# Half-unit loading, splitting and projection of the second dense weight unit at kernel start

A Trainium2 kernel in raw Bass, reviewed for correctness before it was run.

## The reference

~~~python
import math
import jax, jax.numpy as jnp
from jax import lax
import numpy as np
D_MODEL = 1024
BATCH = 1
SEQ = 256
DEPTH = 2
CHUNK = 64
Q_BLOCK = 128
HEAD_DIM = 64
A_HEADS = 8
A_KV_HEADS = 2
A_WINDOW = 128
A_WINDOW_CHUNKS = A_WINDOW // CHUNK
B_HEADS = 8
FORGET_BIAS_INIT = 2.0
C_HEADS = D_MODEL // (2 * HEAD_DIM)
A_Q = A_HEADS * HEAD_DIM
A_KV = A_KV_HEADS * HEAD_DIM
B_W = B_HEADS * HEAD_DIM
EVEN_IN = A_Q + 2 * A_KV + 3 * B_W + B_HEADS
EVEN_MIX = A_Q + B_W
C_QK = 2 * C_HEADS * HEAD_DIM
C_V = C_HEADS * 2 * HEAD_DIM
ODD_IN = 2 * C_QK + C_V
D_FF = 2816
N_EXPERTS = 8
TOP_K = 2
D_FF_EXPERT = 3584
MOE_BLOCK = 256
N_EVEN = (DEPTH + 1) // 2
N_ODD = DEPTH // 2
ALPHA = (2.0 * DEPTH) ** 0.25
BETA = (8.0 * DEPTH) ** -0.25
LN_EPS = 1e-5
RMS_EPS = 1e-5
NEG_INF = -1e30
kernel_name = "hybrid_swa_fox_diffattn_moe_deepnorm"
def layer_norm(x, g, b):
    xf = x.astype(jnp.float32)
    mu = jnp.mean(xf, axis=-1, keepdims=True)
    var = jnp.mean(jnp.square(xf - mu), axis=-1, keepdims=True)
    return ((xf - mu) * lax.rsqrt(var + LN_EPS) * g + b).astype(x.dtype)
def alibi_slopes(n):
    return jnp.asarray(2.0 ** (-8.0 * np.arange(1, n + 1) / n), dtype=jnp.float32)
def swiglu(x, w_gate, w_up, w_down):
    return jnp.dot(jax.nn.silu(jnp.dot(x, w_gate)) * jnp.dot(x, w_up), w_down)
def sliding_window_sink_attention(q, k, v, sinks, slopes):
    bsz, seq, n_heads, dh = q.shape
    n_kv = k.shape[2]
    grp = n_heads // n_kv
    n_chunks = seq // CHUNK
    lead = (A_WINDOW_CHUNKS - 1) * CHUNK
    band = A_WINDOW_CHUNKS * CHUNK
    qc = q.reshape(bsz, n_chunks, CHUNK, n_kv, grp, dh)
    pad = ((0, 0), (lead, 0), (0, 0), (0, 0))
    kc = jnp.pad(k, pad).reshape(bsz, n_chunks + A_WINDOW_CHUNKS - 1, CHUNK, n_kv, dh)
    vc = jnp.pad(v, pad).reshape(bsz, n_chunks + A_WINDOW_CHUNKS - 1, CHUNK, n_kv, dh)
    kb = jnp.concatenate([kc[:, j:j + n_chunks] for j in range(A_WINDOW_CHUNKS)], axis=2)
    vb = jnp.concatenate([vc[:, j:j + n_chunks] for j in range(A_WINDOW_CHUNKS)], axis=2)
    s = jnp.einsum('bcikgd,bcjkd->bckgij', qc, kb).astype(jnp.float32) * (dh ** -0.5)
    qi = jnp.arange(CHUNK)[:, None]
    kj = jnp.arange(band)[None, :]
    dist = jnp.abs(qi - kj + lead).astype(jnp.float32)
    s = s - slopes.reshape(n_kv, grp, 1, 1) * dist
    key_pos = jnp.arange(n_chunks)[:, None] * CHUNK + jnp.arange(band)[None, :] - lead
    valid = (key_pos >= 0)[None, :, None, None, None, :]
    s = jnp.where(valid, s, NEG_INF)
    sink = sinks.astype(jnp.float32).reshape(1, 1, n_kv, grp, 1, 1)
    m = jnp.maximum(jnp.max(s, axis=-1, keepdims=True), sink)
    p = jnp.exp(s - m)
    probs = p / (jnp.sum(p, axis=-1, keepdims=True) + jnp.exp(sink - m))
    o = jnp.einsum('bckgij,bcjkd->bcikgd', probs.astype(v.dtype), vb)
    return o.reshape(bsz, seq, n_heads * dh)
def forgetting_attention(q, k, v, log_f):
    bsz, seq, n_heads, dh = q.shape
    cum = jnp.cumsum(log_f.astype(jnp.float32), axis=1).transpose(0, 2, 1)
    outs = []
    for blk in range(seq // Q_BLOCK):
        lo, hi = blk * Q_BLOCK, (blk + 1) * Q_BLOCK
        s = jnp.einsum('bihd,bjhd->bhij', q[:, lo:hi], k[:, :hi]).astype(jnp.float32) * (dh ** -0.5)
        s = s + cum[:, :, lo:hi, None] - cum[:, :, None, :hi]
        causal = jnp.arange(lo, hi)[:, None] >= jnp.arange(hi)[None, :]
        s = jnp.where(causal, s, NEG_INF)
        p = jax.nn.softmax(s, axis=-1)
        outs.append(jnp.einsum('bhij,bjhd->bihd', p.astype(v.dtype), v[:, :hi]))
    return jnp.concatenate(outs, axis=1).reshape(bsz, seq, n_heads * dh)
def differential_attention(q, k, v, lam, slopes):
    bsz, seq, _, n_heads, dh = q.shape
    outs = []
    for blk in range(seq // Q_BLOCK):
        lo, hi = blk * Q_BLOCK, (blk + 1) * Q_BLOCK
        s = jnp.einsum('biphd,bjphd->bphij', q[:, lo:hi], k[:, :hi]).astype(jnp.float32) * (dh ** -0.5)
        tpos = jnp.arange(lo, hi)[:, None]
        spos = jnp.arange(hi)[None, :]
        dist = jnp.abs(tpos - spos).astype(jnp.float32)
        s = s - slopes[:, None, None] * dist
        mask = (spos // CHUNK) <= (tpos // CHUNK)
        s = jnp.where(mask, s, NEG_INF)
        p = jax.nn.softmax(s, axis=-1)
        a = p[:, 0] - lam * p[:, 1]
        outs.append(jnp.einsum('bhij,bjhd->bihd', a.astype(v.dtype), v[:, :hi]))
    return jnp.concatenate(outs, axis=1)
def even_mixer(x, w_in, b_forget, sinks, w_out):
    bsz, seq, _ = x.shape
    h = jnp.dot(x, w_in)
    cuts = [A_Q, A_Q + A_KV, A_Q + 2 * A_KV, A_Q + 2 * A_KV + B_W,
            A_Q + 2 * A_KV + 2 * B_W, A_Q + 2 * A_KV + 3 * B_W]
    qa, ka, va, qb, kb, vb, fb = jnp.split(h, cuts, axis=-1)
    qa = qa.reshape(bsz, seq, A_HEADS, HEAD_DIM)
    ka = ka.reshape(bsz, seq, A_KV_HEADS, HEAD_DIM)
    va = va.reshape(bsz, seq, A_KV_HEADS, HEAD_DIM)
    qb = qb.reshape(bsz, seq, B_HEADS, HEAD_DIM)
    kb = kb.reshape(bsz, seq, B_HEADS, HEAD_DIM)
    vb = vb.reshape(bsz, seq, B_HEADS, HEAD_DIM)
    log_f = jax.nn.log_sigmoid((fb + b_forget).astype(jnp.float32))
    oa = sliding_window_sink_attention(qa, ka, va, sinks, alibi_slopes(A_HEADS))
    ob = forgetting_attention(qb, kb, vb, log_f)
    return jnp.dot(jnp.concatenate([oa, ob], axis=-1), w_out)
def odd_mixer(x, w_in, lq1, lk1, lq2, lk2, subln_g, w_out, lambda_init):
    bsz, seq, _ = x.shape
    h = jnp.dot(x, w_in)
    q, k, v = jnp.split(h, [C_QK, 2 * C_QK], axis=-1)
    q = q.reshape(bsz, seq, 2, C_HEADS, HEAD_DIM)
    k = k.reshape(bsz, seq, 2, C_HEADS, HEAD_DIM)
    v = v.reshape(bsz, seq, C_HEADS, 2 * HEAD_DIM)
    lam = (jnp.exp(jnp.sum(lq1.astype(jnp.float32) * lk1.astype(jnp.float32)))
           - jnp.exp(jnp.sum(lq2.astype(jnp.float32) * lk2.astype(jnp.float32))) + lambda_init)
    o = differential_attention(q, k, v, lam, alibi_slopes(C_HEADS)).astype(jnp.float32)
    o = o * lax.rsqrt(jnp.mean(jnp.square(o), axis=-1, keepdims=True) + RMS_EPS)
    o = (o * subln_g * (1.0 - lambda_init)).astype(x.dtype)
    return jnp.dot(o.reshape(bsz, seq, C_HEADS * 2 * HEAD_DIM), w_out)
def moe_swiglu(x, w_router, w_gate, w_up, w_down):
    bsz, seq, d = x.shape
    xt = x.reshape(-1, d)
    n_tok = xt.shape[0]
    n_assign = n_tok * TOP_K
    logits = jnp.dot(xt, w_router).astype(jnp.float32)
    top_logit, top_e = lax.top_k(logits, TOP_K)
    gate = jax.nn.softmax(top_logit, axis=-1)
    flat_e = top_e.reshape(-1).astype(jnp.int32)
    flat_tok = jnp.arange(n_assign, dtype=jnp.int32) // TOP_K
    order = jnp.argsort(flat_e)
    sorted_e = flat_e[order]
    sorted_tok = flat_tok[order]
    sorted_gate = gate.reshape(-1)[order]
    counts = jnp.bincount(flat_e, length=N_EXPERTS).astype(jnp.int32)
    padded_counts = ((counts + MOE_BLOCK - 1) // MOE_BLOCK) * MOE_BLOCK
    padded_end = jnp.cumsum(padded_counts)
    padded_start = padded_end - padded_counts
    start = jnp.cumsum(counts) - counts
    rank = jnp.arange(n_assign, dtype=jnp.int32) - start[sorted_e]
    dest = padded_start[sorted_e] + rank
    n_rows = n_assign + N_EXPERTS * MOE_BLOCK
    n_blocks = n_rows // MOE_BLOCK
    row_tok = jnp.zeros((n_rows,), jnp.int32).at[dest].set(sorted_tok)
    row_w = jnp.zeros((n_rows,), jnp.float32).at[dest].set(sorted_gate)
    block_e = jnp.minimum(
        jnp.searchsorted(padded_end, jnp.arange(n_blocks, dtype=jnp.int32) * MOE_BLOCK, side='right'),
        N_EXPERTS - 1).astype(jnp.int32)
    x_rows = xt[row_tok].reshape(n_blocks, MOE_BLOCK, d)
    def expert_block(args):
        xb, e = args
        return swiglu(xb, w_gate[e], w_up[e], w_down[e])
    y_rows = lax.map(expert_block, (x_rows, block_e)).reshape(n_rows, d)
    y_rows = y_rows * row_w[:, None].astype(y_rows.dtype)
    out = jax.ops.segment_sum(y_rows, row_tok, num_segments=n_tok)
    return out.reshape(bsz, seq, d)
def setup_inputs(seed: int = 0) -> dict:
    key = jax.random.key(seed)
    ks = iter(jax.random.split(key, 32))
    def nrm(shape, scale):
        return scale * jax.random.normal(next(ks), shape, jnp.float32)
    D = D_MODEL
    return {
        "x": nrm((BATCH, SEQ, D), 1.0),
        "e_w_in": nrm((N_EVEN, D, EVEN_IN), D ** -0.5),
        "e_b_forget": FORGET_BIAS_INIT + nrm((N_EVEN, B_HEADS), 0.1),
        "e_sinks": nrm((N_EVEN, A_HEADS), 0.5),
        "e_w_out": nrm((N_EVEN, EVEN_MIX, D), BETA * EVEN_MIX ** -0.5),
        "e_ln1_g": 1.0 + nrm((N_EVEN, D), 0.02),
        "e_ln1_b": nrm((N_EVEN, D), 0.02),
        "e_w_gate": nrm((N_EVEN, D, D_FF), D ** -0.5),
        "e_w_up": nrm((N_EVEN, D, D_FF), D ** -0.5),
        "e_w_down": nrm((N_EVEN, D_FF, D), BETA * D_FF ** -0.5),
        "e_ln2_g": 1.0 + nrm((N_EVEN, D), 0.02),
        "e_ln2_b": nrm((N_EVEN, D), 0.02),
        "o_w_in": nrm((N_ODD, D, ODD_IN), D ** -0.5),
        "o_lambda_q1": nrm((N_ODD, HEAD_DIM), 0.1),
        "o_lambda_k1": nrm((N_ODD, HEAD_DIM), 0.1),
        "o_lambda_q2": nrm((N_ODD, HEAD_DIM), 0.1),
        "o_lambda_k2": nrm((N_ODD, HEAD_DIM), 0.1),
        "o_subln_g": 1.0 + nrm((N_ODD, 2 * HEAD_DIM), 0.02),
        "o_w_out": nrm((N_ODD, C_V, D), BETA * C_V ** -0.5),
        "o_ln1_g": 1.0 + nrm((N_ODD, D), 0.02),
        "o_ln1_b": nrm((N_ODD, D), 0.02),
        "o_w_router": nrm((N_ODD, D, N_EXPERTS), D ** -0.5),
        "o_w_gate": nrm((N_ODD, N_EXPERTS, D, D_FF_EXPERT), D ** -0.5),
        "o_w_up": nrm((N_ODD, N_EXPERTS, D, D_FF_EXPERT), D ** -0.5),
        "o_w_down": nrm((N_ODD, N_EXPERTS, D_FF_EXPERT, D), BETA * D_FF_EXPERT ** -0.5),
        "o_ln2_g": 1.0 + nrm((N_ODD, D), 0.02),
        "o_ln2_b": nrm((N_ODD, D), 0.02),
    }
def reference(x, e_w_in, e_b_forget, e_sinks, e_w_out, e_ln1_g, e_ln1_b,
              e_w_gate, e_w_up, e_w_down, e_ln2_g, e_ln2_b,
              o_w_in, o_lambda_q1, o_lambda_k1, o_lambda_q2, o_lambda_k2, o_subln_g,
              o_w_out, o_ln1_g, o_ln1_b, o_w_router, o_w_gate, o_w_up, o_w_down,
              o_ln2_g, o_ln2_b):
    for layer in range(DEPTH):
        if layer % 2 == 0:
            i = layer // 2
            mix = even_mixer(x, e_w_in[i], e_b_forget[i], e_sinks[i], e_w_out[i])
            x = layer_norm(ALPHA * x + mix, e_ln1_g[i], e_ln1_b[i])
            ffn = swiglu(x, e_w_gate[i], e_w_up[i], e_w_down[i])
            x = layer_norm(ALPHA * x + ffn, e_ln2_g[i], e_ln2_b[i])
        else:
            i = layer // 2
            lambda_init = 0.8 - 0.6 * math.exp(-0.3 * layer)
            mix = odd_mixer(x, o_w_in[i], o_lambda_q1[i], o_lambda_k1[i], o_lambda_q2[i],
                            o_lambda_k2[i], o_subln_g[i], o_w_out[i], lambda_init)
            x = layer_norm(ALPHA * x + mix, o_ln1_g[i], o_ln1_b[i])
            ffn = moe_swiglu(x, o_w_router[i], o_w_gate[i], o_w_up[i], o_w_down[i])
            x = layer_norm(ALPHA * x + ffn, o_ln2_g[i], o_ln2_b[i])
    return x
_drawn_inputs = setup_inputs
def setup_inputs(seed=0):
    import zlib
    import numpy as np
    out = dict(_drawn_inputs(seed))
    spreads = {}
    factors = {'e_b_forget': 64.0,
     'e_sinks': 8.0,
     'o_lambda_q1': 3.264,
     'o_lambda_k1': 5.007,
     'o_lambda_q2': 3.233,
     'o_lambda_k2': 4.407,
     'o_subln_g': 7.521,
     'o_ln2_g': 7.793,
     'o_ln2_b': 7.844}
    for name, (base, spread) in spreads.items():
        noise = np.random.default_rng([zlib.crc32(name.encode()), seed]).standard_normal(out[name].shape)
        drawn = base * np.exp(spread * noise) if base else spread * noise
        out[name] = __import__('jax').numpy.asarray(drawn.astype(out[name].dtype))
    for name, factor in factors.items():
        out[name] = (out[name] * factor).astype(out[name].dtype)
    return out
~~~

## The kernel before

This version passed the check below.

Parts that the change does not touch are left out, as marked.

~~~python
from contextlib import ExitStack
import numpy as np
import concourse.bass as bass
from concourse import mybir
ALU = mybir.AluOpType
ACT = mybir.ActivationFunctionType
AX_X = mybir.AxisListType.X
F32 = mybir.dt.float32
F32R = mybir.dt.float32r
I32 = mybir.dt.int32
P = 128
D = 1024
TOK = 256
TB = TOK // P
KT = D // P
CHUNK = 64
DH = 64
HEADS = 8
A_Q, A_KV, B_W = 512, 128, 512
D_FF = 2816
N_EXP = 8
D_FFE = 3584
ALPHA = 4.0 ** 0.25
EPS = 1e-5
LAMBDA_INIT = 0.8 - 0.6 * float(np.exp(-0.3))
BIG = 3.0e38
UNIT = 2048
FC = D_FF // 256
EC = D_FFE // 512
U_IN_E, U_OUT, U_FFN, U_IN_O = 10, 4, 3 * FC, 12
K_OUT_E = U_IN_E
K_FFN = K_OUT_E + U_OUT
K_IN_O = K_FFN + U_FFN
K_OUT_O = K_IN_O + U_IN_O
N_DENSE = K_OUT_O + U_OUT
PER_EXP = 6 * EC
SPLIT_AHEAD = 3
N_MOE = N_EXP * PER_EXP
N_PASS1 = N_MOE + SPLIT_AHEAD
DENSE_SLOTS = 7
SLOTS = 14
assert N_DENSE % DENSE_SLOTS == 0 and PER_EXP % SLOTS == 0
assert N_DENSE % SPLIT_AHEAD == 0 and PER_EXP % SPLIT_AHEAD == 0
FFN_ORDER = []
# ... lines 45 to 47 left out
EXP_ORDER = []
# ... lines 49 to 53 left out
C_ID, C_TRI, C_QS, C_IOTA, C_REV, C_TOK, C_END = 0, 128, 384, 388, 516, 524, 526
BIAS_W = 384
B_A, B_B, B_C, B_END = 0, 384, 768, 1152
GROUPS = [("A", 0, 0), ("A", 1, 0), ("B", 0, 0), ("B", 1, 0),
          ("C", 0, 0), ("C", 0, 1), ("C", 1, 0), ("C", 1, 1)]
TR_BEFORE = [0]
for _kind, _qblk, _map in GROUPS:
    TR_BEFORE.append(TR_BEFORE[-1] + (2 * (_qblk + 1) if _kind != "C" or _map == 1 else 0))
WARM_START, WARM_FIRST, WARM_NORM, WARM_HEADS = 9, 7, 12, 2
WARM_ROUTE = (8, 8, 4, 3, 8)
# ... lines 64 to 78 left out
LAST_SLOT = moe_slot(N_MOE - SLOTS)[0]
TAIL_BANKS = (7, 4, 0, 2)
PICK_AT = (26, 29, 32, 35)
ROWS_AT = (0, 2, 4, 6, 8, 10, 12)
def trunk(nc, x_in, w_dense, w_moe, cst, bias_cst, vec_rows, sinks, b_forget, lam_rows, subln, w_router, out):
    with ExitStack() as ctx:
        def sb(name, shape, dt=F32):
            return ctx.enter_context(nc.sbuf_tensor(name, shape, dt))
        def sem(name):
            return ctx.enter_context(nc.semaphore(name))
# ... lines 89 to 121 left out
        cum_rows = nc.dram_tensor("cum_rows", (8, TOK), F32, kind="Internal").ap()
        pick_row = mx[:, 0, 0:2 * TB].bitcast(I32)
        pick_gate = rec[:, 0, 0:2 * TB]
        y_rows = nc.dram_tensor("y_rows", (N_EXP * P, D), F32, kind="Internal").ap()
        x_rows = nc.dram_tensor("x_rows", (TOK, D), F32, kind="Internal").ap()
# ... lines 127 to 136 left out
        S = [extra[:, 6144 + 2048 * i:8192 + 2048 * i].rearrange("p (h n) -> p h n", h=8) for i in range(2)]
# ... lines 138 to 140 left out
        PT = 2 * PT2 + [None, PT2[0], None, PT2[1]]
# ... lines 142 to 152 left out
        picked = [spare[:, D * i:D * i + D] for i in range(3)] + [y]
        xo = raw[:, (LAST_SLOT + 1) * UNIT:(LAST_SLOT + 2) * UNIT].rearrange("p (t n) -> p t n", t=TB)
        bias = work[:, 0:B_END]
        wr_raw = extra[:, 5712:5776].rearrange("p (k n) -> p k n", n=8)
        sub_g = work[:, B_END:B_END + 128]
        lam_in = extra[:, 5520:5712].rearrange("p (i n) -> p i n", n=DH)
        lam_in2 = biasb[:, 0, 0:DH]
        ohot = work[:, 1024:1280].rearrange("p (t s) -> p t s", t=TB)
        def out_half(t, nn):
            return t[:, 4 - 4 * nn:8 - 4 * nn, P:TOK]
        def expert_hidden(c, f):
            if c < EC - 1:
                return hth[:, f * P:(f + 1) * P], htl[:, f * P:(f + 1) * P]
            return xth[:, f, P:TOK], xtl[:, f, P:TOK]
        def expert_hidden_all(c):
            if c < EC - 1:
                return [t[:, :].rearrange("p (k n) -> p k n", k=4) for t in (hth, htl)]
            return [t[:, 0:4, P:TOK] for t in (xth, xtl)]
        def out_bank(nn):
            return ps[5 + nn][:, :].rearrange("p (k n) -> p k n", k=4)
        rt = [spare[:, 16 * i:16 * i + 16].rearrange("p (t n) -> p t n", t=TB) for i in range(16)]
        r1 = [spare[:, 256 + 2 * i:258 + 2 * i] for i in range(9)]
        ident = con[:, C_ID:C_ID + 128]
        tri = con[:, C_TRI:C_TRI + 128]
        ones = con[:, C_TRI + 128:C_TRI + 256]
        iota = con[:, C_IOTA:C_IOTA + 128]
        revidx = con[:, C_REV:C_REV + 8]
        ps = [ctx.enter_context(nc.psum_tensor(f"ps{i}", [P, 512], F32)) for i in range(8)]
        loaded = [sem(f"loaded{i}") for i in range(SLOTS)]
        first_in = sem("first_half_unit_in")
        first_hi = sem("first_half_unit_hi_ready")
        first_lo = sem("first_half_unit_lo_ready")
        c_in = sem("consts_in")
        x_here = [sem(f"x_block{tb}_in") for tb in range(TB)]
        small_in = sem("small_rows_in")
        tables_in = sem("bias_and_router_in")
        gb_in = sem("gain_bias_in")
        hi_rdy = sem("hi_ready")
        lo_rdy = sem("lo_ready")
        w_used = sem("w_used")
        src_rdy = sem("src_ready")
        x_half = sem("x_first_half_ready")
        y_left = sem("branch_sum_left_halves_ready")
        xt_ps = sem("xt_in_psum")
        xth_rdy = sem("xth_ready")
        xtl_rdy = sem("xtl_ready")
        in_ev = sem("proj_evacuated")
        s_ps = sem("scores_in_psum")
        s_max = sem("scores_biased")
        neg_rdy = sem("negmax_ready")
        e_rdy = sem("exp_ready")
        snk_exp = sem("sink_exp_ready")
        tr_ps = sem("probs_t_in_psum")
        pt_ev = sem("probs_t_ready")
        o_ps = sem("attn_out_in_psum")
        o_ev = sem("attn_out_ready")
        fg_v = sem("forget_vector")
        fg_s = sem("forget_scalar")
        cum_ps = sem("cum_in_psum")
# ... lines 212 to 273 left out
        OUT_BANKS = [(0,), (1,), (2,), (3,), None, (0, 1), None, (2, 3)]
# ... lines 275 to 280 left out
        BETWEEN = [{4: [("scores", 0, 4)], 5: [("turn", 0, 0), ("scores", 1, 0)],
# ... lines 282 to 284 left out
                    9: [("turn", 5, 0), ("scores", 6, 0)], 10: [("scores", 7, 0)],
                    11: [("values", 5, 12), ("turn", 7, 0)]}]
        def heads_in_psum(qblk):
            return [ps[OUT_BANKS[5 + 2 * qblk][h // 4]][:, (h % 4) * P:(h % 4) * P + P] for h in range(8)]
        VALUE_ORDER = (0, 1, 2, 3, 5, 7)
        SCORE_ORDER = (0, 2, 1, 3, 4, 6, 5, 7)
        def score_at(h):
            return ps[2 * (h % 2) + h // 4], (h // 2 % 2) * 256
        def unit(t, j):
            return t[:, j % SPLIT_AHEAD, :]
        def as_cols(t, j):
            return unit(t, j).rearrange("p (k n) -> p k n", k=KT)
        def as_rows(t, j):
            return unit(t, j).rearrange("p (k n) -> p k n", k=2)
        def as_half(t, j):
            return unit(t, j).rearrange("p (k n) -> p k n", k=4)
        def yb(tb, n):
            return ps[4 + 2 * tb + n]
        block = ctx.enter_context(nc.Block())
        @block.sync
        def _(sp):
            def load(src, s):
                sp.dma_start(raw[:, s * UNIT:(s + 1) * UNIT], src).then_inc(loaded[s], 16)
            sp.dma_start(x[:, 0, :], x_in[0, 0:P, :]).then_inc(x_here[0], 16)
            sp.dma_start(raw[:, 0:UNIT // 2], w_dense[0][:, 0:UNIT // 2]).then_inc(first_in, 16)
            sp.dma_start(x[:, 1, :], x_in[0, P:2 * P, :]).then_inc(x_here[1], 16)
            sp.dma_start(raw[:, UNIT // 2:UNIT], w_dense[0][:, UNIT // 2:UNIT]).then_inc(loaded[0], 16)
            for k in range(1, N_DENSE):
                if k >= DENSE_SLOTS:
                    sp.wait_ge(lo_rdy, k - DENSE_SLOTS + 1)
                load(w_dense[k], dense_slot(k)[0])
            for m in range(SLOTS):
                if m < DENSE_SLOTS - 1:
                    sp.wait_ge(o_ps, 6)
                elif m == DENSE_SLOTS - 1:
                    for tb in range(TB):
                        sp.wait_ge(src_rdy, 7 + tb)
                        sp.dma_start(x_rows[tb * P:(tb + 1) * P, :], x[:, tb, :]).then_inc(xr_out, 16)
                else:
                    sp.wait_ge(lo_rdy, N_DENSE + m - 2 * DENSE_SLOTS + 1)
                load(w_moe[m], moe_slot(m)[0])
            with sp.Fori(0, N_EXP - 1) as e:
                for j in range(PER_EXP):
                    if j == 4:
                        sp.wait_ge(ye_rdy, e * 2 + 1)
                        sp.dma_start(y_rows[bass.ds(e * P, P), :], y).then_inc(y_out, 16)
                    sp.wait_ge(lo_rdy, e * PER_EXP + (N_DENSE + j + 1))
                    load(w_moe[e * PER_EXP + (SLOTS + j)], moe_slot(SLOTS + j)[0])
            for m in range(SLOTS + (N_EXP - 1) * PER_EXP, N_MOE):
                if m == SLOTS + (N_EXP - 1) * PER_EXP + 4:
                    sp.wait_ge(ye_rdy, (N_EXP - 1) * 2 + 1)
                    sp.dma_start(y_rows[(N_EXP - 1) * P:N_EXP * P, :], y).then_inc(y_out, 16)
                sp.wait_ge(lo_rdy, N_DENSE + m - SLOTS + 1)
                load(w_moe[m], moe_slot(m)[0])
            def store(n):
                for tb in range(TB):
                    for c, done, before in ((slice(0, 512), x_half, 6), (slice(512, D), src_rdy, 8)):
                        sp.wait_ge(done, before + 2 * n + tb + 1)
                        sp.dma_start(out[0, tb * P:(tb + 1) * P, c], xo[:, tb, c]).then_inc(stored, 16)
            sp.wait_ge(flag_rdy, 1)
            more = sp.value_load(flag[0:1, 0:1], min_val=0, max_val=1)
            store(0)
            with sp.If(more > 0):
                sp.wait_ge(stored, 64)
                for m in range(SLOTS):
                    load(w_moe[m], moe_slot(m)[0])
                with sp.Fori(N_EXP, 2 * N_EXP - 1) as e:
                    for j in range(PER_EXP):
                        sp.wait_ge(lo_rdy, e * PER_EXP + (N_DENSE + j + 1))
                        load(w_moe[(e - N_EXP) * PER_EXP + (SLOTS + j)], moe_slot(SLOTS + j)[0])
                for m in range(SLOTS + (N_EXP - 1) * PER_EXP, N_PASS1):
                    sp.wait_ge(lo_rdy, N_DENSE + N_MOE + m - SLOTS + 1)
                    load(w_moe[m], moe_slot(m)[0])
                store(1)
                sp.wait_ge(stored, 128)
            with sp.Else():
                sp.wait_ge(stored, 64)
        @block.gpsimd
        def _(pool):
# ... lines 364 to 367 left out
            pool.dma_start(sub_g, subln.partition_broadcast(P)).then_inc(small_in, 16)
            pool.wait_ge(loaded[1], 16)
            pool.dma_start(bias, bias_cst).then_inc(tables_in, 16)
            pool.dma_start(wr_raw, w_router).then_inc(tables_in, 16)
# ... lines 372 to 378 left out
            def gather_rows(n):
                pool.wait_ge(ix_rdy, n)
                pool.wait_ge(ga_ps, n)
                pool.indirect_dma_start(out=xg, out_offset=None, in_=x_rows[:, :],
                                        in_offset=bass.IndirectOffsetOnAxis(ap=slot_tok[:, 0:1], axis=0),
                                        bounds_check=TOK - 1, oob_is_err=False).then_inc(ga_in, 16)
            pool.wait_ge(s_max, 8 * len(GROUPS))
            pool.memset(y, 0.0).then_inc(ye_rdy, 1)
# ... lines 387 to 392 left out
            for i in range(2 * TB):
                pool.indirect_dma_start(out=picked[i], out_offset=None, in_=y_rows[:, :],
                                        in_offset=bass.IndirectOffsetOnAxis(ap=pick_row[:, i:i + 1], axis=0),
                                        bounds_check=N_EXP * P - 1, oob_is_err=False).then_inc(pick_in, 16)
            pool.wait_ge(lo_rdy, N_DENSE + N_MOE - SLOTS + 1)
            pool.dma_start(gb_last, vec_rows[3].partition_broadcast(P)).then_inc(gb_in, 16)
            pool.wait_ge(flag_rdy, 1)
            more = pool.value_load(flag[0:1, 0:1], min_val=0, max_val=1)
            with pool.If(more > 0):
                for n in range(N_EXP, 2 * N_EXP + 1):
                    gather_rows(n)
                pool.wait_ge(lo_rdy, N_DENSE + N_MOE + N_PASS1)
                pool.dma_start(gb_last, vec_rows[3].partition_broadcast(P)).then_inc(gb_in, 16)
            with pool.Else():
                pool.nop()
        @block.tensor
        def _(pe):
            mm = pe.matmul
            def three(o, lh, ll, rh, rl, start, stop):
                mm(o, lh, rh, start=start, stop=False)
                mm(o, lh, rl, start=False, stop=False)
                return mm(o, ll, rh, start=False, stop=stop)
            def keep_warm(n, bank, tile=ident):
                for _ in range(n):
                    mm(ps[bank][:, 0:P], tile, tile, start=True, stop=True)
            def turn(t, tiles=range(4), wait=True):
                src = acc if t in (1, 4) else x
                for j in tiles:
# ... lines 421 to 438 left out
                if wait:
                    turned(t, tiles[-1])
            def turned(t, i):
                pe.wait_ge(xth_rdy, 4 * t + i + 1)
                pe.wait_ge(xtl_rdy, 4 * t + i + 1)
            def to_rows(k, bank):
                h, l = as_cols(whi, k), as_cols(wlo, k)
                for b in range(2):
                    for kt in range(KT):
                        c = slice(b * P, b * P + P)
                        r = three(ps[bank][:, b * TOK:(b + 1) * TOK], h[:, kt, c], l[:, kt, c],
                                  xth[:, kt, :], xtl[:, kt, :], kt == 0, kt == KT - 1)
                return r
            def to_rows_wide(k, bank):
                h, l = as_cols(whi, k), as_cols(wlo, k)
                for b in range(2):
                    for kt in range(KT):
                        c = slice(b * P, b * P + P)
                        mm(ps[bank + b][:, :], h[:, kt, c], xt[:, kt, :, :], start=kt == 0, stop=False)
                        r = mm(ps[bank + b][:, 0:TOK], l[:, kt, c], xth[:, kt, :], start=False, stop=kt == KT - 1)
                return r
            def to_cols(k, bank, n, blocks=range(TB)):
                h, l = as_cols(whi, k), as_cols(wlo, k)
                for tb in blocks:
                    for kt in range(KT):
                        t = slice(tb * P, tb * P + P)
                        r = three(ps[bank][:, tb * 256:tb * 256 + n], xth[:, kt, t], xtl[:, kt, t],
                                  h[:, kt, 0:n], l[:, kt, 0:n], kt == 0, kt == KT - 1)
                return r
            def first_cols():
                h, l = as_cols(whi, 0), as_cols(wlo, 0)
                pe.wait_ge(first_lo, 1)
                for half in range(2):
                    if half == 1:
                        pe.wait_ge(lo_rdy, 1)
                    for tb in range(TB):
                        if half == 0 and tb == 1:
                            turn(0, (2, 3))
                        for kt in range(4 * half, 4 * half + 4):
                            t = slice(tb * P, tb * P + P)
                            r = three(ps[4][:, tb * 256:tb * 256 + 256], xth[:, kt, t], xtl[:, kt, t],
                                      h[:, kt, :], l[:, kt, :], tb == 0 and kt == 0, tb == 1 and kt == KT - 1)
                return r
            def project(k0, kinds):
                g = 0 if k0 == 0 else 4
                seen = 0 if k0 == 0 else U_IN_E
                for i, width in enumerate(kinds):
                    k = k0 + i
                    if i >= 2:
                        pe.wait_ge(in_ev, seen + i - 1)
                    if k:
                        pe.wait_ge(lo_rdy, k + 1)
                    r = first_cols() if k == 0 else to_cols(k, 4 + i % 2, width) if width else to_rows(k, 4 + i % 2)
                    r.then_inc(w_used, 1)
                    if k == 3:
                        cumulate()
                    for what, j, n in BETWEEN[g // 4].get(i, ()):
                        if n:
                            pe.wait_ge(in_ev, seen + n)
                        if what == "scores":
                            scores(j)
                        if what == "turn":
                            turn_probs(j)
                        if what == "values":
                            values(j)
            def scores(g):
                kind, qblk, mp = GROUPS[g]
                nk = P * (qblk + 1)
                q_cols = slice(qblk * P, qblk * P + P)
                if g in (2, 4):
                    pe.wait_ge(o_ev, g)
                elif g:
                    pe.wait_ge(s_max, 8 * g)
                for h in SCORE_ORDER:
                    rows = slice(64 * (h % 2), 64 * (h % 2) + 64)
                    if kind == "A":
                        q, kk = qa[rows, h // 2, q_cols], ka[rows, int(h // 4 != h % 2), 0:nk]
                    elif kind == "B":
                        q, kk = qb[rows, h // 2, q_cols], kb[rows, h // 2, 0:nk]
                    else:
# ... lines 519 to 524 left out
            def cumulate():
# ... lines 526 to 531 left out
                mm(o[:, P:TOK], logf[:, 0, :], ones, start=True, stop=False)
                mm(o[:, P:TOK], logf[:, 1, :], tri, start=False, stop=True).then_inc(cum_ps, 1)
            def turn_probs(g):
                n = TR_BEFORE[g]
# ... lines 536 to 583 left out
            def out_rows(k0, u, tb):
                pe.wait_ge(lo_rdy, k0 + u + 1)
                mix(k0 + u, tb, u == 0, u == U_OUT - 1,
                    lambda r2, tb: xth[:, 2 * u + r2, tb * P:(tb + 1) * P],
# ... lines 588 to 633 left out
            for i, (what, c) in enumerate(FFN_ORDER):
                k = K_FFN + i
                pe.wait_ge(lo_rdy, k + 1)
                if what == "down":
                    if c < FC - 2:
# ... lines 639 to 678 left out
            pe.wait_ge(xtl_rdy, 4 * 5 + 2)
            logits(0, xtl).then_inc(lg_ps, 1)
            pe.wait_ge(xth_rdy, 4 * 5 + 4)
            logits(1, xth)
            pe.wait_ge(xtl_rdy, 4 * 5 + 4)
            logits(1, xtl).then_inc(lg_ps, 1)
            chosen = rt[10]
            pe.wait_ge(sel_rdy, 1)
# ... lines 687 to 746 left out
            def expert(e, last=False, again=False):
# ... lines 748 to 759 left out
                for j, (what, c, half) in enumerate(EXP_ORDER):
                    if j == 0:
                        pe.wait_ge(ga_hi, e + 1)
                        pe.wait_ge(ga_lo, e + 1)
                    pe.wait_ge(lo_rdy, e * PER_EXP + (N_DENSE + j + 1))
                    if what == "down":
                        if half == 0:
# ... lines 767 to 823 left out
        def _(act):
            A = act.activation
            def hi(wait, used, j, slot):
                act.wait_ge(loaded[slot], wait)
                if used is not None:
                    act.wait_ge(w_used, used)
                A(unit(whi, j), raw[:, slot * UNIT:(slot + 1) * UNIT], ACT.Copy).then_inc(hi_rdy, 1)
            def split(k):
                s, n = dense_slot(k)
                hi(16 * n, k - SPLIT_AHEAD + 1 if k >= SPLIT_AHEAD else None, k, s)
            def splits(k):
                if k + 2 not in (K_FFN, K_IN_O, N_DENSE):
                    split(k + SPLIT_AHEAD)
            def turned(t, tiles=range(4)):
                for i in tiles:
                    tb, half, bank = tile_of(t, i)
                    act.wait_ge(xt_ps, 4 * t + i + 1)
                    A(xth[:, 4 * half:4 * half + 4, tb * P:(tb + 1) * P],
                      ps[bank][:, :].rearrange("p (k n) -> p k n", k=4), ACT.Copy).then_inc(xth_rdy, 1)
            chained = [0]
            def link(r):
# ... lines 845 to 870 left out
            def probs_out(g):
# ... lines 872 to 876 left out
                for kt in range(GROUPS[g][1] + 1):
                    for half in range(2):
                        act.wait_ge(tr_ps, n + 1)
                        A(PT[g][:, kt, half * 512:(half + 1) * 512], ps[prob_banks(g)[half]][:, :],
                          ACT.Copy).then_inc(pt_ev, 1)
                        n += 1
            def between(layer, i):
# ... lines 884 to 895 left out
            def evac_even(i):
# ... lines 897 to 905 left out
                elif i == 3:
                    r = A(ka[:, :, :], b, ACT.Copy)
                elif i < 6:
                    r = A(qb[:, 2 * (i - 4):2 * (i - 4) + 2, :], b, ACT.Copy, scale=DH ** -0.5)
                elif i < 8:
                    r = A(kb[:, 2 * (i - 6):2 * (i - 6) + 2, :], b, ACT.Copy)
                else:
                    r = A(ve[:, :, A_KV + (i - 8) * 256:A_KV + (i - 7) * 256], b, ACT.Copy)
                r.then_inc(in_ev, 1)
            def evac_odd(i):
                b = ps[4 + i % 2][:, :].rearrange("p (b t) -> p b t", b=2)
                act.wait_ge(w_used, K_IN_O + i + 1)
                if i >= 8:
                    r = A(vo[:, :, (i - 8) * 256:(i - 7) * 256], b, ACT.Copy)
                else:
                    blk = 4 * (i // 4) + 2 * (i % 2)
                    if i % 4 < 2:
                        for s in range(2):
                            r = A(qo[:, blk + s, :], b[:, s, :], ACT.Copy,
                                  scale=con[:, C_QS + (blk + s) % 4:C_QS + (blk + s) % 4 + 1])
                    else:
                        r = A(ko[:, blk:blk + 2, :], b, ACT.Copy)
                r.then_inc(in_ev, 1)
            act.dma_start(con[:, :], cst).then_inc(c_in, 16)
            act.wait_ge(c_in, 16)
            A(lam[:, 0:1], con[:, 0:1], ACT.Copy)
            turned(0, (0, 1))
            act.wait_ge(first_in, 16)
            A(whi[:, 0, 0:UNIT // 2], raw[:, 0:UNIT // 2], ACT.Copy).then_inc(first_hi, 1)
            turned(0, (2, 3))
            act.wait_ge(loaded[0], 16)
            A(whi[:, 0, UNIT // 2:UNIT], raw[:, UNIT // 2:UNIT], ACT.Copy).then_inc(hi_rdy, 1)
            split(1)
            split(2)
            for k in range(N_DENSE):
                if k < U_IN_E:
                    evac_even(k)
                if K_IN_O <= k < K_OUT_O:
                    evac_odd(k - K_IN_O)
                if k == K_FFN - 1:
                    norm(k, 0, 2)
                if K_FFN <= k < K_IN_O:
                    what, c = FFN_ORDER[k - K_FFN]
                    if what == "gate":
                        act.wait_ge(w_used, k + 1)
                        if c:
                            act.wait_ge(f_lo, c)
                        for b in range(2):
                            A(gate_sum[:, b, :], ps[b][:, TOK:], ACT.Copy).then_inc(f_part, 1)
                        act.wait_ge(f_gate, c + 1)
                        A(htmp[:, :], htmp[:, :], ACT.Silu).then_inc(f_silu, 1)
                    if what == "up":
                        act.wait_ge(w_used, k + 1)
                        if c:
                            act.wait_ge(f_h, c)
                        for b in range(2):
                            A(up_sum[:, b, :], ps[2 + b][:, TOK:], ACT.Copy).then_inc(f_part, 1)
                    n = hidden_after(what, c)
                    if n is not None:
                        act.wait_ge(w_used, k + 1)
                        act.wait_ge(f_h, n + 1)
                        A(hidden(n)[0], gate_sum, ACT.Copy).then_inc(f_hi, 1)
                if k == K_IN_O - 1:
                    norm(k, 1, 3)
                if k == N_DENSE - 1:
                    norm(k, 2, 5)
                if k == 3:
                    act.wait_ge(cum_ps, 2)
                    A(cum_t, ps[7][0:8, 0:TOK], ACT.Copy).then_inc(cum_rdy, 1)
                if k not in (U_IN_E - 1, N_DENSE - 1):
                    splits(k)
# ... lines 977 to 987 left out
                if k == 3:
                    act.wait_ge(tables_in, 2 * 16)
                    A(wrh, wr_raw, ACT.Copy).then_inc(wr_h, 1)
                if k == U_IN_E - 1:
                    even_end()
# ... lines 993 to 1014 left out
            def hidden_hi(e, c):
                act.wait_ge(m_tr, e * EC + (c + 1))
                A(expert_hidden_all(c)[0], ps[4][:, :].rearrange("p (k n) -> p k n", k=4), ACT.Copy).then_inc(m_hi, 1)
            def expert(e, last=False, again=False):
                for j, (what, c, half) in enumerate(EXP_ORDER):
# ... lines 1020 to 1024 left out
                    if j == PER_EXP - 1:
                        if last:
                            act.wait_ge(y_half, 1)
                            A(out_half(xth, 0), out_bank(0), ACT.Copy).then_inc(ye_rdy, 1)
                        act.wait_ge(w_used, e * PER_EXP + (N_DENSE + j + 1))
                        if not (last or again):
                            act.wait_ge(y_out, e * 16 + 16)
                        for nn in range(1 if last else 0, 2):
                            A(out_half(xth, nn) if last or again else y[:, nn * 512:(nn + 1) * 512].rearrange(
                                "p (k n) -> p k n", k=4), out_bank(nn), ACT.Copy).then_inc(ye_rdy, 1)
                    if j == 6 and last:
                        A(acc[:, :, :], x[:, :, :], ACT.Copy, scale=ALPHA).then_inc(acc_rdy, 1)
                    if j < PER_EXP - 3 or not last:
                        hi(e * (16 * (PER_EXP // SLOTS)) + 16 * n, e * PER_EXP + (N_DENSE + j + 1), j, s)
                    if j == 6 and (last or again):
                        act.wait_ge(oht_ps, e - (N_EXP - 2))
                        A(ohot_t[:, :], ps[7][:, 0:256], ACT.Copy).then_inc(oht_rdy, 1)
                    if (what, half) == ("up", 1) and c < EC - 1:
                        gated(e, j, c)
# ... lines 1044 to 1079 left out
        def _(dve):
# ... lines 1081 to 1085 left out
            def lo(count, j, slot):
                dve.wait_ge(hi_rdy, count)
                dve.tensor_tensor(unit(wlo, j), raw[:, slot * UNIT:(slot + 1) * UNIT],
                                  unit(whi, j).bitcast(F32), ALU.subtract).then_inc(lo_rdy, 1)
            def split(k):
                lo(k + 1, k, dense_slot(k)[0])
            def splits(k):
                if k + 2 not in (K_FFN, K_IN_O, N_DENSE):
                    split(k + SPLIT_AHEAD)
            def turned(t, tiles=range(4)):
                for i in tiles:
                    tb, half, bank = tile_of(t, i)
                    part = (slice(None), slice(4 * half, 4 * half + 4), slice(tb * P, (tb + 1) * P))
                    dve.wait_ge(xth_rdy, 4 * t + i + 1)
                    dve.tensor_tensor(xtl[part], ps[bank][:, :].rearrange("p (k n) -> p k n", k=4),
                                      xth[part].bitcast(F32), ALU.subtract).then_inc(xtl_rdy, 1)
            def score_max(g):
                kind, qblk, _ = GROUPS[g]
# ... lines 1104 to 1197 left out
            def norm_sum(k, n, tb):
                for h in range(2):
# ... lines 1200 to 1203 left out
                    else:
                        dve.wait_ge(w_used, k + 1)
                    c = slice(h * 512, h * 512 + 512)
                    dve.scalar_tensor_tensor(out=acc[:, tb, c], in0=x[:, tb, c], scalar=ALPHA,
                                             in1=yb(tb, h)[:, :], op0=ALU.mult, op1=ALU.add,
                                             accum_out=stats[:, tb, h:h + 1]).then_inc(added, 1)
                dve.wait_ge(added, 4 * n + 2 * tb + 2)
                negated_mean(tb)
            def norm_end(n, tb, roots, gb):
                if tb == 0:
                    dve.wait_ge(gb_in, 16 * (n + 1))
                dve.wait_ge(mean_rdy, 2 * n + tb + 1)
                link(dve.scalar_tensor_tensor(out=x[:, tb, :], in0=acc[:, tb, :], scalar=stats[:, tb, 3:4],
                                              in1=gb[:, 0, :], op0=ALU.add, op1=ALU.mult))
                dve.wait_ge(std_rdy, roots + tb + 1)
                link(dve.reciprocal(std[:, tb, 0:1], std[:, tb, 0:1]))
                for c, done in ((slice(0, 512), x_half), (slice(512, D), src_rdy)):
                    dve.scalar_tensor_tensor(out=x[:, tb, c], in0=x[:, tb, c], scalar=std[:, tb, 0:1],
                                             in1=gb[:, 1, c], op0=ALU.mult, op1=ALU.add).then_inc(done, 1)
            def norm(k, n, roots, t):
                norm_sum(k, n, 0)
                norm_end(n, 0, roots, gb_extra)
                norm_sum(k, n, 1)
                norm_end(n, 1, roots, gb_extra)
                turned(t)
                if k < N_DENSE - 1:
                    split(k - 1 + SPLIT_AHEAD)
            dve.memset(htmp[:, 0:P], 0.0).then_inc(zeroed, 1)
            link(dve.memset(eps[:, :], EPS))
            dve.wait_ge(c_in, 16)
            for tiles, part, ready, done in (((0, 1), slice(0, UNIT // 2), first_hi, first_lo),
                                             ((2, 3), slice(UNIT // 2, UNIT), hi_rdy, lo_rdy)):
                turned(0, tiles)
                dve.wait_ge(ready, 1)
                dve.tensor_tensor(wlo[:, 0, part], raw[:, part], whi[:, 0, part].bitcast(F32), ALU.subtract).then_inc(done, 1)
            split(1)
            split(2)
            for k in range(N_DENSE):
                if k < U_IN_E:
                    between(0, k)
                if K_IN_O <= k < K_OUT_O:
                    between(1, k - K_IN_O)
                if k == K_FFN - 1:
                    norm(k, 0, 0, 2)
                if K_FFN <= k < K_IN_O:
                    what, c = FFN_ORDER[k - K_FFN]
                    if what != "down":
                        n0, o, done = (0, gate_sum, f_gate) if what == "gate" else (2, up_sum, f_up)
                        for b in range(2):
                            dve.wait_ge(f_part, 4 * c + n0 + b + 1)
                            r = dve.tensor_tensor(o[:, b, :], ps[n0 + b][:, 0:TOK], o[:, b, :], ALU.add)
                        r.then_inc(done, 1)
                    if what == "up":
                        dve.wait_ge(f_up, c + 1)
                        dve.wait_ge(f_silu, c + 1)
                        dve.tensor_tensor(gate_sum, gate_sum, up_sum, ALU.mult).then_inc(f_h, 1)
                    n = hidden_after(what, c)
                    if n is not None:
                        h, l = hidden(n)
                        dve.wait_ge(f_hi, n + 1)
                        dve.tensor_tensor(l, gate_sum, h.bitcast(F32), ALU.subtract).then_inc(f_lo, 1)
                if k == K_IN_O - 1:
                    norm(k, 1, 2, 3)
# ... lines 1267 to 1270 left out
                if k == 1:
# ... lines 1272 to 1298 left out
                    dve.tensor_tensor(logf[:, :, :], fz[:, 8, :].rearrange("p (t n) -> p t n", t=TB),
                                      fz[:, 7, :].rearrange("p (t n) -> p t n", t=TB), ALU.subtract).then_inc(fg_v, 1)
                if k == 3:
                    dve.wait_ge(tables_in, 2 * 16)
                    dve.wait_ge(cum_ps, 1)
                    link(dve.tensor_copy(cumtok[:, :, :], ps[6][:, 0:16].rearrange("p (t n) -> p t n", t=TB)))
                    dve.wait_ge(wr_h, 1)
                    dve.tensor_tensor(wrl, wr_raw, wrh.bitcast(F32), ALU.subtract).then_inc(wr_l, 1)
                if k == 5:
                    dve.wait_ge(cum_in, 16)
# ... lines 1309 to 1334 left out
            for tb in range(TB):
# ... lines 1336 to 1342 left out
                dve.scalar_tensor_tensor(out=chosen[:, tb, :], in0=cand[:, tb, :], scalar=r1[5][:, tb:tb + 1],
                                         in1=oh1[:, tb, :], op0=ALU.is_equal, op1=ALU.add).then_inc(sel_rdy, 1)
            dve.tensor_tensor(r1[2], r1[1], r1[0], ALU.subtract).then_inc(top_v, 1)
            dve.memset(gates[:, :, 0:1], 0.0)
            dve.memset(posm[:, :, 16:17], -1.0)
# ... lines 1348 to 1391 left out
            def hidden_lo(e, c):
                dve.wait_ge(m_hi, e * EC + (c + 1))
                h, l = expert_hidden_all(c)
                dve.tensor_tensor(l, ps[4][:, :].rearrange("p (k n) -> p k n", k=4), h.bitcast(F32),
                                  ALU.subtract).then_inc(m_lo, 1)
            def picked_sum(i):
                if i == 0:
# ... lines 1399 to 1480 left out
            def last_norm(n):
# ... lines 1482 to 1490 left out
                for tb in range(TB):
                    dve.wait_ge(std_rdy, 2 * n + 2 + tb + 1)
                    link(dve.reciprocal(std[:, tb, 0:1], std[:, tb, 0:1]))
                    for c, done in ((slice(0, 512), x_half), (slice(512, D), src_rdy)):
                        dve.scalar_tensor_tensor(out=xo[:, tb, c], in0=xo[:, tb, c], scalar=std[:, tb, 0:1],
                                                 in1=gb_last[:, 1, c], op0=ALU.mult, op1=ALU.add).then_inc(done, 1)
            with dve.Fori(0, N_EXP - 1) as e:
                expert(e)
# ... lines 1499 to 1572 left out
def kernel(**inputs):
# ... lines 1574 to 1594 left out
    args = [nc.dram_tensor(k, v.shape, mybir.dt.from_np(v.dtype), kind="ExternalInput").ap()
            for k, v in arrays.items()]
    out = nc.dram_tensor("out", (1, TOK, D), F32, kind="ExternalOutput").ap()
# ... lines 1598 to 1601 left out
~~~

## The change

The change shortens the start of the kernel by treating dense unit 1 as unit 0 was already treated. Its 2048 columns arrive in two DMAs, and ScalarE and VectorE split each half into high and low parts as it lands. TensorE starts the four k-tiles of the first half before the second half is ready. The existing `first_in`, `first_hi` and `first_lo` semaphores are extended to count both units, and a new `second_rows` accumulates unit 1 in `ps[5]` in half-unit order.

~~~diff
--- before.py
+++ after.py
@@ -178,11 +178,11 @@
         iota = con[:, C_IOTA:C_IOTA + 128]
         revidx = con[:, C_REV:C_REV + 8]
         ps = [ctx.enter_context(nc.psum_tensor(f"ps{i}", [P, 512], F32)) for i in range(8)]
         loaded = [sem(f"loaded{i}") for i in range(SLOTS)]
-        first_in = sem("first_half_unit_in")
-        first_hi = sem("first_half_unit_hi_ready")
-        first_lo = sem("first_half_unit_lo_ready")
+        first_in = sem("first_halves_of_units_in")
+        first_hi = sem("first_halves_of_units_hi_ready")
+        first_lo = sem("first_halves_of_units_lo_ready")
         c_in = sem("consts_in")
         x_here = [sem(f"x_block{tb}_in") for tb in range(TB)]
         small_in = sem("small_rows_in")
         tables_in = sem("bias_and_router_in")
@@ -308,9 +308,11 @@
             sp.dma_start(x[:, 0, :], x_in[0, 0:P, :]).then_inc(x_here[0], 16)
             sp.dma_start(raw[:, 0:UNIT // 2], w_dense[0][:, 0:UNIT // 2]).then_inc(first_in, 16)
             sp.dma_start(x[:, 1, :], x_in[0, P:2 * P, :]).then_inc(x_here[1], 16)
             sp.dma_start(raw[:, UNIT // 2:UNIT], w_dense[0][:, UNIT // 2:UNIT]).then_inc(loaded[0], 16)
-            for k in range(1, N_DENSE):
+            sp.dma_start(raw[:, UNIT:UNIT + UNIT // 2], w_dense[1][:, 0:UNIT // 2]).then_inc(first_in, 16)
+            sp.dma_start(raw[:, UNIT + UNIT // 2:2 * UNIT], w_dense[1][:, UNIT // 2:UNIT]).then_inc(loaded[1], 16)
+            for k in range(2, N_DENSE):
                 if k >= DENSE_SLOTS:
                     sp.wait_ge(lo_rdy, k - DENSE_SLOTS + 1)
                 load(w_dense[k], dense_slot(k)[0])
             for m in range(SLOTS):
@@ -478,18 +480,30 @@
                             t = slice(tb * P, tb * P + P)
                             r = three(ps[4][:, tb * 256:tb * 256 + 256], xth[:, kt, t], xtl[:, kt, t],
                                       h[:, kt, :], l[:, kt, :], tb == 0 and kt == 0, tb == 1 and kt == KT - 1)
                 return r
+            def second_rows():
+                h, l = as_cols(whi, 1), as_cols(wlo, 1)
+                pe.wait_ge(first_lo, 2)
+                for half in range(2):
+                    if half == 1:
+                        pe.wait_ge(lo_rdy, 2)
+                    for b in range(2):
+                        for kt in range(4 * half, 4 * half + 4):
+                            c = slice(b * P, b * P + P)
+                            r = three(ps[5][:, b * TOK:(b + 1) * TOK], h[:, kt, c], l[:, kt, c],
+                                      xth[:, kt, :], xtl[:, kt, :], b == 0 and kt == 0, b == 1 and kt == KT - 1)
+                return r
             def project(k0, kinds):
                 g = 0 if k0 == 0 else 4
                 seen = 0 if k0 == 0 else U_IN_E
                 for i, width in enumerate(kinds):
                     k = k0 + i
                     if i >= 2:
                         pe.wait_ge(in_ev, seen + i - 1)
-                    if k:
+                    if k > 1:
                         pe.wait_ge(lo_rdy, k + 1)
-                    r = first_cols() if k == 0 else to_cols(k, 4 + i % 2, width) if width else to_rows(k, 4 + i % 2)
+                    r = first_cols() if k == 0 else second_rows() if k == 1 else to_cols(k, 4 + i % 2, width) if width else to_rows(k, 4 + i % 2)
                     r.then_inc(w_used, 1)
                     if k == 3:
                         cumulate()
                     for what, j, n in BETWEEN[g // 4].get(i, ()):
@@ -934,9 +948,12 @@
             A(whi[:, 0, 0:UNIT // 2], raw[:, 0:UNIT // 2], ACT.Copy).then_inc(first_hi, 1)
             turned(0, (2, 3))
             act.wait_ge(loaded[0], 16)
             A(whi[:, 0, UNIT // 2:UNIT], raw[:, UNIT // 2:UNIT], ACT.Copy).then_inc(hi_rdy, 1)
-            split(1)
+            act.wait_ge(first_in, 32)
+            A(whi[:, 1, 0:UNIT // 2], raw[:, UNIT:UNIT + UNIT // 2], ACT.Copy).then_inc(first_hi, 1)
+            act.wait_ge(loaded[1], 16)
+            A(whi[:, 1, UNIT // 2:UNIT], raw[:, UNIT + UNIT // 2:2 * UNIT], ACT.Copy).then_inc(hi_rdy, 1)
             split(2)
             for k in range(N_DENSE):
                 if k < U_IN_E:
                     evac_even(k)
@@ -1230,14 +1247,16 @@
                     split(k - 1 + SPLIT_AHEAD)
             dve.memset(htmp[:, 0:P], 0.0).then_inc(zeroed, 1)
             link(dve.memset(eps[:, :], EPS))
             dve.wait_ge(c_in, 16)
-            for tiles, part, ready, done in (((0, 1), slice(0, UNIT // 2), first_hi, first_lo),
-                                             ((2, 3), slice(UNIT // 2, UNIT), hi_rdy, lo_rdy)):
-                turned(0, tiles)
-                dve.wait_ge(ready, 1)
-                dve.tensor_tensor(wlo[:, 0, part], raw[:, part], whi[:, 0, part].bitcast(F32), ALU.subtract).then_inc(done, 1)
-            split(1)
+            for k in range(2):
+                for half, ready, done in ((0, first_hi, first_lo), (1, hi_rdy, lo_rdy)):
+                    if k == 0:
+                        turned(0, (2 * half, 2 * half + 1))
+                    part = slice(half * UNIT // 2, (half + 1) * UNIT // 2)
+                    dve.wait_ge(ready, k + 1)
+                    dve.tensor_tensor(wlo[:, k, part], raw[:, k * UNIT + part.start:k * UNIT + part.stop],
+                                      whi[:, k, part].bitcast(F32), ALU.subtract).then_inc(done, 1)
             split(2)
             for k in range(N_DENSE):
                 if k < U_IN_E:
                     between(0, k)
~~~

## The check

The check is the build for the chip, then a run in the instruction-level simulator with its race detector on. The run must end, and the outputs must be finite and agree with the reference within bounds. The ways it can end:

A. it passes
B. a data race: two accesses to the same memory (SBUF, PSUM or DRAM) that nothing orders, a PSUM bank conflict among them
C. a semaphore race: a wait that different increments can meet, or an increment or clear that is not ordered with a wait and can change what the wait sees
D. deadlock or hang: instructions wait on each other for ever, whether the build finds the cycle, the simulator stops, or the run times out
E. NaN or inf turns up in an output or on the way
F. wrong values: finite, but they differ from the reference by more than the check allows
G. a read of memory that was never written or still holds another tile's data, or an access out of bounds
H. the build refuses the kernel: no space, an operand or instruction that the hardware rules do not allow, or a check of the builder such as low-precision accumulation
I. the chip stops the program with an error

## The review, before the run

**`first_in` (least trusted).** Before the change one DMA incremented this semaphore and ScalarE waited for 16. Now SP issues `raw[:, 0:UNIT // 2]` with `.then_inc(first_in, 16)`, then x block 1, then the second half of unit 0. After those it issues `raw[:, UNIT:UNIT + UNIT // 2]` with `.then_inc(first_in, 16)`. SP waits for nothing between the two, so both can be in flight at once.

ScalarE still runs `act.wait_ge(first_in, 16)` before it reads `raw[:, 0:UNIT // 2]`. The 16 is not one event. The Trainium skill's DMA page says the up-to-16 engines of a DMA each post their own +1, and that DMAs from one issuing engine do not complete in FIFO order. A 128-partition tile uses all 16 engines. Fifteen increments from unit 0's half plus one from unit 1's half make 16 while one engine's share of unit 0 is still missing. That page names this case and asks for one semaphore per in-flight slot.

The queue position of the second DMA does not close this. No wait by SP on `first_hi` or `first_in` separates the two, so its increment is unordered with ScalarE's wait for 16. The later `act.wait_ge(first_in, 32)` is sound, because 32 is the full total.

The rest of the visible code avoids this pattern. `x_here` has one semaphore per block, and `loaded` has one per slot with reuse gated by `lo_rdy`. `tables_in` and `stored` are waited for only at the total of the DMAs issued so far. This is the one visible place where an intermediate count is awaited with two DMAs outstanding.

**`first_hi`, `first_lo`.** Each has one in-order producer, ScalarE and VectorE respectively. The waits are 1 then 2 on `first_hi`, and 1 (`first_cols`) then 2 (`second_rows`) on `first_lo`. Safe.

**`hi_rdy`, `lo_rdy`.** Only the second half of each unit increments them, so unit 0 gives 1 and unit 1 gives 2, as before. `split(2)` still brings 3. All later waits of the form `lo_rdy, k + 1` keep their meaning.

**`loaded[1]`.** It still receives 16 from unit 1, now from the second half only. The first half is covered by `first_in` at 32. Unit 8 goes back into slot 1 after `lo_rdy` 2. That follows VectorE's subtracts of both halves, which in turn follow ScalarE's copies. Safe.

**`whi[:, 1]`, `wlo[:, 1]`.** The first half is ordered to TensorE by `first_lo` 2 and the second by `lo_rdy` 2. Unit 4 overwrites them only after `w_used` 2, which the last matmul of `second_rows` posts. Safe.

**`ps[5]`.** The only `start=True` is at `b == 0 and kt == 0`. It clears the written-bits of the whole bank, so the first write to columns 256:512 overwrites and the later writes add. Half 1 continues both column groups with no new start. `first_cols` uses the same flags on `ps[4]`, including the single stop. Safe.

**Layouts.** `as_cols` gives 8 k-tiles of 256 columns, so a cut at 1024 is exactly k-tiles 0–3 and 4–7. The slices in `raw` are 2048:3072 and 3072:4096. Operands and bank match `to_rows(1, 5)`. All four `xth`/`xtl` tiles are ready, because `first_cols` has run `turn(0, (2, 3))`.

**Hang.** ScalarE's order is unit 0 first half, `turned(0, (2, 3))`, unit 0 second half, then unit 1. None of these waits depends on unit 1's matmuls. No cycle found.

**Numerics.** The summation per output is the same three products per k-tile in the same k order. No change.

Chances: A 13%, B 7%, C 75%, D 1%, E 1%, F 1%, G 1%, H 1%, I 0%.

Forecast: C.

## The result

The version failed with a semaphore race.

~~~text
SemaphoreRace: Activation (I-6400) waits for semaphore $114 first_halves_of_units_in >= 16, which can be met by SP (I-53) (incremented it to 16) and also by SP (I-56) (incremented it to 32): on hardware the wait may pass after either.
~~~

## The repair

A later version passed the same check. Against the failing version:

~~~diff
--- before.py
+++ after.py
@@ -173,19 +173,19 @@
         rt = [spare[:, 16 * i:16 * i + 16].rearrange("p (t n) -> p t n", t=TB) for i in range(16)]
         r1 = [spare[:, 256 + 2 * i:258 + 2 * i] for i in range(9)]
         ident = con[:, C_ID:C_ID + 128]
         tri = con[:, C_TRI:C_TRI + 128]
         ones = con[:, C_TRI + 128:C_TRI + 256]
         iota = con[:, C_IOTA:C_IOTA + 128]
         revidx = con[:, C_REV:C_REV + 8]
         ps = [ctx.enter_context(nc.psum_tensor(f"ps{i}", [P, 512], F32)) for i in range(8)]
         loaded = [sem(f"loaded{i}") for i in range(SLOTS)]
-        first_in = sem("first_halves_of_units_in")
+        first_in = [sem(f"first_half_of_unit{k}_in") for k in range(2)]
         first_hi = sem("first_halves_of_units_hi_ready")
         first_lo = sem("first_halves_of_units_lo_ready")
         c_in = sem("consts_in")
         x_here = [sem(f"x_block{tb}_in") for tb in range(TB)]
         small_in = sem("small_rows_in")
         tables_in = sem("bias_and_router_in")
         gb_in = sem("gain_bias_in")
         hi_rdy = sem("hi_ready")
         lo_rdy = sem("lo_ready")
@@ -300,22 +300,22 @@
             return unit(t, j).rearrange("p (k n) -> p k n", k=4)
         def yb(tb, n):
             return ps[4 + 2 * tb + n]
         block = ctx.enter_context(nc.Block())
         @block.sync
         def _(sp):
             def load(src, s):
                 sp.dma_start(raw[:, s * UNIT:(s + 1) * UNIT], src).then_inc(loaded[s], 16)
             sp.dma_start(x[:, 0, :], x_in[0, 0:P, :]).then_inc(x_here[0], 16)
-            sp.dma_start(raw[:, 0:UNIT // 2], w_dense[0][:, 0:UNIT // 2]).then_inc(first_in, 16)
+            sp.dma_start(raw[:, 0:UNIT // 2], w_dense[0][:, 0:UNIT // 2]).then_inc(first_in[0], 16)
             sp.dma_start(x[:, 1, :], x_in[0, P:2 * P, :]).then_inc(x_here[1], 16)
             sp.dma_start(raw[:, UNIT // 2:UNIT], w_dense[0][:, UNIT // 2:UNIT]).then_inc(loaded[0], 16)
-            sp.dma_start(raw[:, UNIT:UNIT + UNIT // 2], w_dense[1][:, 0:UNIT // 2]).then_inc(first_in, 16)
+            sp.dma_start(raw[:, UNIT:UNIT + UNIT // 2], w_dense[1][:, 0:UNIT // 2]).then_inc(first_in[1], 16)
             sp.dma_start(raw[:, UNIT + UNIT // 2:2 * UNIT], w_dense[1][:, UNIT // 2:UNIT]).then_inc(loaded[1], 16)
             for k in range(2, N_DENSE):
                 if k >= DENSE_SLOTS:
                     sp.wait_ge(lo_rdy, k - DENSE_SLOTS + 1)
                 load(w_dense[k], dense_slot(k)[0])
             for m in range(SLOTS):
                 if m < DENSE_SLOTS - 1:
                     sp.wait_ge(o_ps, 6)
                 elif m == DENSE_SLOTS - 1:
@@ -938,24 +938,24 @@
                             r = A(qo[:, blk + s, :], b[:, s, :], ACT.Copy,
                                   scale=con[:, C_QS + (blk + s) % 4:C_QS + (blk + s) % 4 + 1])
                     else:
                         r = A(ko[:, blk:blk + 2, :], b, ACT.Copy)
                 r.then_inc(in_ev, 1)
             act.dma_start(con[:, :], cst).then_inc(c_in, 16)
             act.wait_ge(c_in, 16)
             A(lam[:, 0:1], con[:, 0:1], ACT.Copy)
             turned(0, (0, 1))
-            act.wait_ge(first_in, 16)
+            act.wait_ge(first_in[0], 16)
             A(whi[:, 0, 0:UNIT // 2], raw[:, 0:UNIT // 2], ACT.Copy).then_inc(first_hi, 1)
             turned(0, (2, 3))
             act.wait_ge(loaded[0], 16)
             A(whi[:, 0, UNIT // 2:UNIT], raw[:, UNIT // 2:UNIT], ACT.Copy).then_inc(hi_rdy, 1)
-            act.wait_ge(first_in, 32)
+            act.wait_ge(first_in[1], 16)
             A(whi[:, 1, 0:UNIT // 2], raw[:, UNIT:UNIT + UNIT // 2], ACT.Copy).then_inc(first_hi, 1)
             act.wait_ge(loaded[1], 16)
             A(whi[:, 1, UNIT // 2:UNIT], raw[:, UNIT + UNIT // 2:2 * UNIT], ACT.Copy).then_inc(hi_rdy, 1)
             split(2)
             for k in range(N_DENSE):
                 if k < U_IN_E:
                     evac_even(k)
                 if K_IN_O <= k < K_OUT_O:
                     evac_odd(k - K_IN_O)
~~~

## Why

The fault lies in two DMA lines and one wait. SP issues `sp.dma_start(raw[:, 0:UNIT // 2], w_dense[0][:, 0:UNIT // 2]).then_inc(first_in, 16)`. Three DMAs later in its program it issues `sp.dma_start(raw[:, UNIT:UNIT + UNIT // 2], w_dense[1][:, 0:UNIT // 2]).then_inc(first_in, 16)`. ScalarE's unchanged wait `act.wait_ge(first_in, 16)` comes before its copy of `raw[:, 0:UNIT // 2]`.

Before the change only one visible DMA incremented `first_in`, so 16 meant that unit 0's first half had landed. After the change the semaphore ends at 32, and 16 is an intermediate count.

The message names the two SP instructions, I-53 and I-56. The distance fits the code: counted from the first `first_in` DMA, x block 1, unit 0's second half and unit 1's first half follow at +1, +2 and +3. I-53 is then unit 0's first half and I-56 is unit 1's.

No line orders the second increment after the wait. SP does no wait between the two DMAs, and nothing from ScalarE or VectorE holds SP back there. Both DMAs can therefore be in flight when ScalarE waits. In the tool's account I-53 brings the count to 16 and I-56 to 32, and the wait for 16 may pass after either.

On the chip the increments come in smaller pieces. With 128 partitions on both sides each DMA uses 16 engines, and each engine adds one. For example, 15 from I-53 and 1 from I-56 make 16 while one engine's share of unit 0 is still missing.

The second wait, `act.wait_ge(first_in, 32)`, is not in the message. It asks for the full total of the two DMAs, so it can pass only when both have landed.

The repair makes `first_in` a list: `first_in = [sem(f"first_half_of_unit{k}_in") for k in range(2)]`. The two DMAs increment `first_in[0]` and `first_in[1]`. The waits become `act.wait_ge(first_in[0], 16)` and `act.wait_ge(first_in[1], 16)`. Each semaphore now has one DMA behind it and one wait for its whole 16, so no other DMA can supply part of the count.

This cures the fault and does not merely quiet the checker, because the count again stands for exactly the bytes that the copy reads. The repaired version passed the same check.

The whole repair is those five lines; the new semaphore names have no effect of their own. `second_rows`, the half-unit copies and subtracts, and the shared `first_hi` and `first_lo` stand unchanged in the version that passed, so they were not the cause. Those two semaphores may be shared because each has a single compute engine that increments it in order.

A wait by SP on `first_in` at 16 before the second DMA should also order the two. It would hold back SP's later loads; not run.

The evidence does not settle how often, if ever, the early pass would happen on hardware. ScalarE first does `turned(0, (0, 1))`, so unit 0's half may usually have landed by then.

## On a chip

The fault could do harm on a chip: ScalarE might copy part of `raw[:, 0:UNIT // 2]` before it has landed and so build wrong high parts of unit 0. This rests on the Trainium skill's DMA page, which tells of stale reads on trn2 when two DMAs in flight share one semaphore; this kernel was not run on a chip.

## The review in hindsight

The review was right. The deciding step was to ask what could make up the count: "Fifteen increments from unit 0's half plus one from unit 1's half make 16". It then looked for a wait by SP between the two DMAs and found none. It also kept the wait for 32 apart as sound, and the message names only the wait for 16.

One claim went further than the checking behind it. The review calls this "the one visible place where an intermediate count is awaited with two DMAs outstanding", but does not go through `dve.wait_ge(gb_in, 16 * (n + 1))`, which also awaits intermediate counts. The DMAs that first meet that wait are in lines left out, so it could not be closed by reading. The passing runs before the change and after the repair show that the check does not object to it.

## What to carry to other kernels

When a change adds a second DMA to a semaphore that had one, look again at every wait already there: a count that was the total has become an intermediate value. Look for a wait on the issuing engine that holds the new DMA until the earlier count has been consumed. If there is none, give each DMA in flight its own semaphore, since issue order on one queue does not order completion. Where two DMAs do share a semaphore and no wait on the issuing engine holds back the later one, check that each wait asks for the full total of every DMA that can be in flight on it.
